# Sliding-window attention, pooling mixer, stick-breaking and differential attention, feed-forward layers

A Trainium2 kernel in Tile, and a series of changes to it. Each change is traced through the code, then its result is given.

The kernel keeps activations transposed, as eight [128, 512] fp32 tiles of `x`, and runs every linear layer, in `lin` or in the mix of `pool_layer`, as three matmuls per 128-row slice over high and low parts, accumulated in one PSUM bank. Weights stream through `wst`, `whi` and `wlo`; ScalarE makes the high part and VectorE the low part. Scratch for each layer lives in a pool opened by `phase` and closed after it, beside the constants in `cp` and the kept tags in `sp_`. `x` is released and reloaded with `hold_x` around the `swa` and `sb` phases to make room. Semaphores and slot releases are derived from the tiles' reads and writes, so a tile waits for a slot of its tag until every access to the earlier holder is done.

## The inputs

The reference program's inputs, by name, type and shape:

~~~text
x: float32 [1, 512, 1024]
norm_g: float32 [2, 1024]
attn_w_in: float32 [1, 1024, 2560]
attn_sinks: float32 [1, 16]
attn_w_out: float32 [1, 1024, 1024]
pool_w_in: float32 [1, 1024, 2048]
pool_w_mix: float32 [1, 4, 256, 256]
pool_scale: float32 [1, 1024]
pool_w_out: float32 [1, 1024, 1024]
final_g: float32 [1024]
w_in_2: float32 [2, 1024, 3072]
w_o_2: float32 [2, 1024, 1024]
attn_norm_2: float32 [2, 1024]
subln_norm_2: float32 [2, 128]
lam_q1_2: float32 [2, 64]
lam_k1_2: float32 [2, 64]
lam_q2_2: float32 [2, 64]
lam_k2_2: float32 [2, 64]
mlp_norm_2: float32 [2, 1024]
w_ff1_2: float32 [2, 1024, 4096]
w_ff2_2: float32 [2, 4096, 1024]
final_norm_2: float32 [1024]
~~~

## The kernel

This version passes the check below.

~~~python
import math
from contextlib import ExitStack, contextmanager
import concourse.bass as bass
import concourse.tile as tile
from concourse import mybir
from concourse._compat import with_exitstack
F32 = mybir.dt.float32
F32R = mybir.dt.float32r
AF = mybir.ActivationFunctionType
ALU = mybir.AluOpType
PSUM = bass.MemoryType.PSUM
KEPT = ("wst", "whi", "wlo", "t", "ev", "ssa", "sh", "sl", "rstd")
P = 128
NT = 5
S = 512
KT = 8
EPS = 1e-6
DEPTH = 2
POOL_WINDOWS = (2, 4, 8, 16)
LAM_INIT = [0.8 - 0.6 * math.exp(-0.3 * l) for l in range(DEPTH)]
C_NORM = 0
C_FINAL = 16
C_ATTN = 24
C_MLP = 40
C_FNORM = 56
C_SCALE = 64
C_SUBLN = 72
N_COLS = 74
@with_exitstack
def two_blocks_kernel(ctx: ExitStack, tc: tile.TileContext, a, out):
    nc = tc.nc
    ctr = [0]
    cp = ctx.enter_context(tc.tile_pool(name="cp", bufs=1))
    sp_ = ctx.enter_context(tc.tile_pool(name="sp", bufs=2))
    pp = ctx.enter_context(tc.tile_pool(name="pp", bufs=1, space=PSUM))
    where = {}
    @contextmanager
    def phase(name, *tags):
        with tc.tile_pool(name=name, bufs=1, reuse_waits="tile") as pool:
            old = dict(where)
            where.update({t: pool for t in tags or (None,)})
            yield
            where.clear()
            where.update(old)
    def sb(shape, dt, tag, bufs):
        ctr[0] += 1
        pool = sp_ if tag in KEPT or tag[:2] in ("xh", "xl") else where.get(tag) or where[None]
        return pool.tile(shape, dt, tag=tag, name=f"{tag}_{ctr[0]}", bufs=bufs)
    def const(shape, dt, tag):
        return cp.tile(shape, dt, tag=tag, name=tag)
    def bank(tag, bufs, shape=(P, 512)):
        ctr[0] += 1
        return pp.tile(list(shape), F32, tag=tag, name=f"{tag}_{ctr[0]}", bufs=bufs)
    def f32(ap):
        return ap.bitcast(F32)
    def mm(o, l, r, start, stop):
        nc.tensor.matmul(o, lhsT=l, rhs=r, start=start, stop=stop, skip_group_check=True)
    def weights(src, nk=KT):
        with tc.high_priority():
            st = sb([P, KT, P], F32, "wst", 2)
            nc.sync.dma_start(st[:, :nk, :], src)
            hi = sb([P, KT, P], F32R, "whi", 3)
            nc.scalar.activation(hi[:, :nk, :], st[:, :nk, :], AF.Copy)
            lo = sb([P, KT, P], F32R, "wlo", 3)
            nc.vector.tensor_sub(lo[:, :nk, :], st[:, :nk, :], f32(hi[:, :nk, :]))
        return hi, lo
    def lin(src, xh, xl):
        nk = len(xh)
        hi, lo = weights(src, nk)
        ps = bank("lin", 2)
        for k in range(nk):
            mm(ps, hi[:, k, :], xh[k], k == 0, False)
            mm(ps, hi[:, k, :], xl[k], False, False)
            mm(ps, lo[:, k, :], xh[k], False, k == nk - 1)
        return ps
    x = []
    def hold_x(name, src):
        ctr[0] += 1
        pool = tc.alloc_tile_pool(name=name, bufs=1, side="right", reuse_waits="tile")
        x.clear()
        for k in range(KT):
            t = pool.tile([P, S], F32, tag=f"x{k}", name=f"{name}_{k}")
            (nc.scalar if k % 2 else nc.gpsimd).dma_start(t, src[k])
            x.append(t)
        return pool
    dpool = ctx.enter_context(tc.tile_pool(name="dram", bufs=1, space=bass.MemoryType.DRAM))
    def rows(v):
        return [v[k * P:(k + 1) * P, :] for k in range(KT)]
    def spill(k, kept):
        t = dpool.tile([P, S], F32, tag=f"xd{len(kept)}_{ctr[0]}", name=f"xd{len(kept)}_{ctr[0]}")
        nc.gpsimd.dma_start(t, x[k])
        kept.append(t)
    xpool = hold_x("x_in", rows(a["x"]))
    par = const([P, N_COLS], F32, "par")
    nc.scalar.dma_start(par, a["par"])
    sinks = const([P, 16], F32, "sinks")
    nc.scalar.dma_start(sinks, a["sinks"])
    lamv = sb([P, DEPTH * 4, 64], F32, "t", NT)
    nc.gpsimd.dma_start(lamv, a["lamv"])
    sq = const([P, 4, P], F32, "sq")
    nc.gpsimd.dma_start(sq, a["sq"])
    ident = sq[:, 0, :]
    sqr = const([P, 3, P], F32R, "sqr")
    nc.vector.tensor_copy(sqr, sq[:, 1:4, :])
    ones, ntri, nones = sqr[:, 0, :], sqr[:, 1, :], sqr[:, 2, :]
    msb = const([P, P], F32, "msb")
    nc.gpsimd.dma_start(msb, a["msb"])
    inv = const([P, 4, 16], F32, "inv")
    nc.gpsimd.dma_start(inv, a["inv"])
    one = const([P, 1], F32, "one")
    nc.vector.memset(one, 1.0)
    zero = const([P, 1], F32, "zero")
    nc.vector.memset(zero, 0.0)
    nsinks = const([P, 16], F32, "nsinks")
    nc.vector.tensor_scalar(nsinks, sinks, -1.0, None, op0=ALU.mult)
    hscale = const([P, 8], F32, "hscale")
    nc.vector.tensor_scalar(hscale, par[:, C_SCALE:C_SCALE + 8], 0.5, None, op0=ALU.mult)
    gsub = const([P, DEPTH], F32, "gsub")
    for l in range(DEPTH):
        nc.vector.tensor_scalar(gsub[:, l:l + 1], par[:, C_SUBLN + l:C_SUBLN + l + 1],
                                1.0 - LAM_INIT[l], None, op0=ALU.mult)
    nlam = const([P, DEPTH], F32, "nlam")
    ldot = const([P, DEPTH * 2], F32, "ldot")
    for l in range(DEPTH):
        for m in range(2):
            j = sb([P, S], F32, "t", NT)[:, 0:64]
            nc.vector.tensor_tensor_reduce(
                out=j, in0=lamv[:, l * 4 + 2 * m, :], in1=lamv[:, l * 4 + 2 * m + 1, :],
                scale=1.0, scalar=0.0, op0=ALU.mult, op1=ALU.add,
                accum_out=ldot[:, l * 2 + m:l * 2 + m + 1])
    lexp = const([P, DEPTH * 2], F32, "lexp")
    nc.scalar.activation(lexp, ldot, AF.Exp)
    for l in range(DEPTH):
        nc.vector.scalar_tensor_tensor(nlam[:, l:l + 1], lexp[:, 2 * l + 1:2 * l + 2], -LAM_INIT[l],
                                       lexp[:, 2 * l:2 * l + 1], op0=ALU.add, op1=ALU.subtract)
    def split(src, tagh, tagl, bufs, shape, hi_eng=None, lo_eng=None):
        bh, bl = bufs if isinstance(bufs, tuple) else (bufs, bufs)
        h = sb(shape, F32R, tagh, bh)
        if hi_eng is None or hi_eng is nc.scalar:
            nc.scalar.activation(h, src, AF.Copy)
        else:
            hi_eng.tensor_copy(h, src)
        lo = sb(shape, F32R, tagl, bl)
        (lo_eng or nc.vector).tensor_sub(lo, src, f32(h))
        return h, lo
    class Norm:
        def __init__(self):
            self.h, self.l, self.acc = [], [], {}
        def square(self, key, k, src):
            if k == 0:
                self.acc[key] = sb([P, S], F32, "ssa", 1) if key == "a" else sb([P, S], F32, "t", NT)
                self.last = nc.scalar.activation(self.acc[key], src, AF.Square)
            else:
                t = sb([P, S], F32, "t", NT)
                self.last = nc.scalar.activation(t, src, AF.Square)
                e = nc.vector if k >= KT - 2 else nc.gpsimd
                e.tensor_add(self.acc[key], self.acc[key], t)
        def scaled(self, k, src, gcol):
            h = sb([P, S], F32R, f"xh{k}", 1)
            nc.scalar.activation(h, src, AF.Copy, scale=gcol)
            lo = sb([P, S], F32R, f"xl{k}", 1)
            nc.vector.scalar_tensor_tensor(lo, src, gcol, f32(h), op0=ALU.mult, op1=ALU.subtract)
            self.h.append(h)
            self.l.append(lo)
        def total(self, key):
            return colsum(self.acc[key])
    def colsum(src):
        h, lo = split(src, "sh", "sl", 1, [P, S])
        ps = bank("tr", 1)
        mm(ps, ones, h, True, False)
        mm(ps, ones, lo, False, True)
        return ps
    nosync = mybir.DependencyInfo(mybir.DependencyClass.NoSync, mybir.DependencyReason.DATA)
    acts = {}
    def order(later, earlier):
        tc.add_manual_dep(later.ins, earlier.ins.name, nosync, reason="table")
    def exp_ln_table(after):
        load = nc.scalar.preload_act_table_set("natural_log_exp_and_others")
        if after is not None:
            order(load, after)
        acts["load"] = load
    def rsqrt(v, tag, bufs=2):
        y = sb([P, S], F32, "t", NT)
        ln = nc.scalar.activation(y, v, AF.Ln)
        if "load" in acts:
            order(ln, acts.pop("load"))
        nc.scalar.activation(y, y, AF.Exp, scale=-0.5)
        b = sb([P, S], F32, "t", NT)
        nc.scalar.activation(b, y, AF.Square)
        nc.vector.scalar_tensor_tensor(b, b, -0.5, v, op0=ALU.mult, op1=ALU.mult)
        r = sb([P, S], F32, tag, bufs)
        nc.vector.scalar_tensor_tensor(r, b, 1.5, y, op0=ALU.add, op1=ALU.mult)
        return r
    def rstd(ps, n, tag="rstd", bufs=2):
        v = sb([P, S], F32, "t", NT)
        nc.vector.tensor_scalar(v, ps, 1.0 / n, EPS, op0=ALU.mult, op1=ALU.add)
        return rsqrt(v, tag, bufs)
    def evac(ps, r, tag="ev", bufs=4):
        t = sb([P, S], F32, tag, bufs)
        nc.vector.tensor_mul(t, ps, r)
        return t
    def stack(src, p0, tag, bufs):
        o0 = 64 - p0
        t = sb([P, S], F32R, tag, bufs)
        nc.scalar.activation(t[p0:p0 + 64, :], src[p0:p0 + 64, :], AF.Copy)
        nc.vector.tensor_sub(t[o0:o0 + 64, :], src[p0:p0 + 64, :], f32(t[p0:p0 + 64, :]))
        return t
    def doubled(src, p0, tagh, tagl, bufs):
        o0 = 64 - p0
        h = sb([P, S], F32R, tagh, bufs)
        lo = sb([P, S], F32R, tagl, bufs)
        s = src[p0:p0 + 64, :]
        nc.scalar.activation(h[p0:p0 + 64, :], s, AF.Copy)
        nc.scalar.activation(h[o0:o0 + 64, :], s, AF.Copy)
        nc.vector.tensor_sub(lo[p0:p0 + 64, :], s, f32(h[p0:p0 + 64, :]))
        nc.vector.tensor_sub(lo[o0:o0 + 64, :], s, f32(h[p0:p0 + 64, :]))
        return h, lo
    def to_tokens(src):
        ps = bank("tr", 1, (P, 4, P))
        for b in range(4):
            nc.tensor.transpose(ps[:, b, :], src[:, b * P:(b + 1) * P], ident)
        return ps
    def v_pair(src, tag, bufs):
        ps = to_tokens(src)
        res = []
        for h in range(2):
            t = sb([P, 4, P], F32R, tag, bufs)
            nc.scalar.activation(t[:, :, 0:64], ps[:, :, h * 64:h * 64 + 64], AF.Copy)
            nc.vector.tensor_sub(t[:, :, 64:128], ps[:, :, h * 64:h * 64 + 64], f32(t[:, :, 0:64]))
            res.append(t)
        return res
    def silu2(z):
        t = sb([P, S], F32, "tnh", 2)
        nc.scalar.activation(t, z, AF.Tanh, scale=0.5)
        nc.vector.scalar_tensor_tensor(t, t, 1.0, z, op0=ALU.add, op1=ALU.mult)
        return t
    def add_to_x(k, ps):
        nc.vector.tensor_add(x[k], x[k], ps)
    def norm_into(col, after=None):
        n = Norm()
        def prep(k):
            if col is not None:
                n.scaled(k, x[k], par[:, col + k:col + k + 1])
            n.square("a", k, x[k])
        return n, prep
    def out_half(w, half, th, tl, after=None):
        for j in range(KT):
            add_to_x(j, lin(w[j][:, half * 4:half * 4 + 4, :], th[half * 4:half * 4 + 4],
                            tl[half * 4:half * 4 + 4]))
            if after is not None:
                after(j)
    def swa_block(g, n, Q, kh, kl, v, O, mswa):
        nk = 1 if n == 0 else 2
        w = nk * P
        k0 = (n + 1) * P - w
        negm = sb([P, 4], F32, "negm", 3)
        den = sb([P, 4], F32, "den", 3)
        pt = sb([P, 4, 256], F32, "p", 2)
        for pr in range(2):
            ps = bank("sc", 3, (P, 2, 256))
            for e in range(2):
                q = Q[2 * pr + e][:, n * P:(n + 1) * P]
                mm(ps[:, e, :w], q, kh[:, k0:k0 + w], True, False)
                mm(ps[:, e, :w], q, kl[:, k0:k0 + w], False, True)
            for e in range(2):
                j = 2 * pr + e
                nc.vector.tensor_tensor_reduce(
                    out=pt[:, j, :w], in0=ps[:, e, :w], in1=mswa[:, 256 - w:], scale=-0.125,
                    scalar=nsinks[:, 4 * g + j:4 * g + j + 1], op0=ALU.add, op1=ALU.min,
                    accum_out=negm[:, j:j + 1])
        for j in range(4):
            nc.scalar.activation(pt[:, j, :w], pt[:, j, :w], AF.Exp, scale=-1.0,
                                 bias=negm[:, j:j + 1], accum_out=den[:, j:j + 1])
        es = sb([P, 4], F32, "es", 3)
        nc.vector.tensor_add(es, sinks[:, 4 * g:4 * g + 4], negm)
        nc.scalar.activation(es, es, AF.Exp)
        nc.vector.tensor_add(den, den, es)
        nc.vector.reciprocal(den, den)
        for j in range(4):
            e = nc.vector if j % 2 else nc.gpsimd
            e.tensor_scalar(pt[:, j, :w], pt[:, j, :w], den[:, j:j + 1], None, op0=ALU.mult)
        pv = bank("pv", 2)
        for b in range(nk):
            tr = bank("tr", 1)
            for j in range(4):
                nc.tensor.transpose(tr[:, j * P:(j + 1) * P], pt[:, j, b * P:(b + 1) * P], ident)
            h, lo = split(tr, "pth", "ptl", 2, [P, S])
            vb = v[:, n - nk + 1 + b, :]
            mm(pv, vb, h, b == 0, False)
            mm(pv, vb, lo, False, b == nk - 1)
        pv4 = pv.rearrange("p (t e q) -> p t e q", t=2, e=2)
        tmp = sb([P, 2, P], F32, "pvt", 2)
        nc.scalar.activation(tmp[0:64], pv4[64:128, :, 0, :], AF.Copy)
        nc.scalar.activation(tmp[64:128], pv4[0:64, :, 1, :], AF.Copy)
        c = slice(n * P, (n + 1) * P)
        nc.vector.tensor_add(O[0:64, :, c], pv4[0:64, :, 0, :], tmp[0:64])
        nc.vector.tensor_add(O[64:128, :, c], pv4[64:128, :, 1, :], tmp[64:128])
    def swa_layer(nrm, r, prep):
        win = a["attn_in"]
        oh, ol = [], []
        with phase("swa"):
            mswa = sb([P, 256], F32, "mswa", 1)
            nc.gpsimd.dma_start(mswa, a["mswa"])
            for i in range(2):
                kf = evac(lin(win[8 + i], nrm.h, nrm.l), r)
                K = [doubled(kf, p0, "pkh", "pkl", 4) for p0 in (0, 64)]
                V = v_pair(evac(lin(win[10 + i], nrm.h, nrm.l), r), "v", 4)
                for g in (2 * i, 2 * i + 1):
                    Q = []
                    for t in range(2):
                        qf = evac(lin(win[2 * g + t], nrm.h, nrm.l), r)
                        Q += [stack(qf, p0, "qs", 8) for p0 in (0, 64)]
                    O = sb([P, 2, S], F32, "o", 2)
                    for n in range(4):
                        swa_block(g, n, Q, *K[g % 2], V[g % 2], O, mswa)
                    for t in range(2):
                        A = silu2(evac(lin(win[12 + 2 * g + t], nrm.h, nrm.l), r))
                        og = sb([P, S], F32, "og", 2)
                        nc.vector.scalar_tensor_tensor(og, O[:, t, :], 0.5, A, op0=ALU.mult, op1=ALU.mult)
                        h, lo = split(og, "uh", "ul", 8, [P, S])
                        oh.append(h)
                        ol.append(lo)
        yield
        out_half(a["attn_out"], 0, oh, ol)
        out_half(a["attn_out"], 1, oh, ol, prep)
    def pool_layer(nrm, r, after):
        pin = a["pool_in"]
        oh, ol = [], []
        mixw = None
        for g in range(4):
            w = POOL_WINDOWS[g]
            th, tl = [], []
            for i in range(2):
                ps = lin(pin[2 * g + i], nrm.h, nrm.l)
                u = sb([P, 16 + S], F32, "u", 2)
                nc.gpsimd.memset(u[:, 0:16], 0.0)
                nc.vector.tensor_mul(u[:, 16:], ps, r)
                s, sh, c = u, 1, 0
                while sh < w:
                    t = sb([P, 16 + S], F32, "ws", 3)
                    c += sh
                    nc.gpsimd.tensor_add(t[:, c:], s[:, c:], s[:, c - sh:16 + S - sh])
                    s = t
                    sh *= 2
                pz = sb([P, S], F32, "pz", 2)
                nc.vector.scalar_tensor_tensor(pz, s[:, 16:], 1.0 / w, u[:, 16:],
                                               op0=ALU.mult, op1=ALU.subtract)
                e = sb([P, 16], F32, "pe", 2)
                nc.vector.tensor_mul(e, s[:, 16:32], inv[:, g, :])
                nc.vector.tensor_sub(pz[:, 0:16], e, u[:, 16:32])
                h, lo = split(pz, "pth", "ptl", 4, [P, S])
                th.append(h)
                tl.append(lo)
            A = [silu2(evac(lin(pin[8 + 2 * g + i], nrm.h, nrm.l), r)) for i in range(2)]
            if g % 2 == 0:
                mixw = weights(a["mix"][g // 2])
            for d in range(2):
                ps = bank("lin", 2)
                for k in range(2):
                    c = (g % 2) * 4 + d * 2 + k
                    mm(ps, mixw[0][:, c, :], th[k], k == 0, False)
                    mm(ps, mixw[0][:, c, :], tl[k], False, False)
                    mm(ps, mixw[1][:, c, :], th[k], False, k == 1)
                og = sb([P, S], F32, "og", 2)
                f = 2 * g + d
                nc.vector.scalar_tensor_tensor(og, ps, hscale[:, f:f + 1], A[d], op0=ALU.mult, op1=ALU.mult)
                h, lo = split(og, "uh", "ul", 8, [P, S])
                oh.append(h)
                ol.append(lo)
        for k in range(KT):
            add_to_x(k, lin(a["pool_out"][k], oh, ol))
            after(k)
    def sb_head(KS, QH, QL, vt, p0, O):
        sph, spl, wh, wl = {}, {}, {}, {}
        for kt in range(3, -1, -1):
            c0 = kt * P
            n = S - c0
            yield
            z = bank("sc", 3)
            kb = KS[:, c0:c0 + P]
            mm(z[:, :n], kb, QH[:, c0:], True, False)
            mm(z[:, :n], kb, QL[:, c0:], False, False)
            nc.vector.tensor_add(z[:, :P], z[:, :P], msb)
            t = sb([P, S], F32, "sbt", 3)
            nc.scalar.activation(t[:, :n], z[:, :n], AF.Abs)
            nc.scalar.activation(t[:, :n], t[:, :n], AF.Exp, scale=-1.0)
            nc.scalar.activation(t[:, :n], t[:, :n], AF.Ln, bias=one)
            nc.vector.scalar_tensor_tensor(t[:, :n], z[:, :n], 0.0, t[:, :n], op0=ALU.max, op1=ALU.add)
            sph[kt], spl[kt] = split(t[:, :n], f"sph{kt}", f"spl{kt}", 2, [P, n], hi_eng=nc.vector)
            mm(z[:, :n], ntri, sph[kt], False, False)
            mm(z[:, :n], ntri, spl[kt], False, kt == 3)
            for k2 in range(kt + 1, 4):
                o = (k2 - kt) * P
                mm(z[:, o:n], nones, sph[k2], False, False)
                mm(z[:, o:n], nones, spl[k2], False, k2 == 3)
            wt = sb([P, S], F32, "sbw", 2)
            nc.scalar.activation(wt[:, :n], z[:, :n], AF.Exp)
            wh[kt], wl[kt] = split(wt[:, :n], f"wh{kt}", f"wl{kt}", 2, [P, n])
        pv = bank("pv", 2)
        for kt in range(4):
            mm(pv[:, kt * P:], vt[:, kt, :], wh[kt], kt == 0, False)
            mm(pv[:, kt * P:], vt[:, kt, :], wl[kt], False, kt == 3)
        tmp = sb([P, S], F32, "sbo", 1)
        o0 = 64 - p0
        nc.scalar.activation(tmp[p0:p0 + 64], pv[o0:o0 + 64], AF.Copy)
        nc.vector.tensor_add(O[p0:p0 + 64], pv[p0:p0 + 64], tmp[p0:p0 + 64])
    def roped(ps, cs):
        r = sb([P, S], F32, "rot", 1)
        for q in range(4):
            s0 = (q ^ 1) * 32
            nc.scalar.activation(r[q * 32:q * 32 + 32], ps[s0:s0 + 32], AF.Copy)
        t = evac(ps, cs[:, 0, :])
        nc.gpsimd.tensor_mul(r, r, cs[:, 1, :])
        nc.vector.tensor_add(t, t, r)
        return t
    def df_head(KS, QH, QL, vh, vl, mdf, l):
        pth = sb([P, 4, S], F32R, "dph", 1)
        ptl = sb([P, 4, S], F32R, "dpl", 1)
        for qt in range(4):
            n = (qt + 1) * P
            negm = sb([P, 2], F32, "dnm", 3)
            den = sb([P, 2], F32, "dden", 3)
            e2 = sb([P, 2, S], F32, "p", 2)
            for m in range(2):
                ps = bank("sc", 3)
                mm(ps[:, :n], QH[m][:, qt * P:(qt + 1) * P], KS[m][:, :n], True, False)
                mm(ps[:, :n], QL[m][:, qt * P:(qt + 1) * P], KS[m][:, :n], False, True)
                nc.vector.tensor_tensor_reduce(
                    out=e2[:, m, :n], in0=ps[:, :n], in1=mdf[:, S - n:], scale=-0.125, scalar=3.0e38,
                    op0=ALU.add, op1=ALU.min, accum_out=negm[:, m:m + 1])
                nc.scalar.activation(e2[:, m, :n], e2[:, m, :n], AF.Exp, scale=-1.0,
                                     bias=negm[:, m:m + 1], accum_out=den[:, m:m + 1])
            nc.vector.reciprocal(den, den)
            nc.vector.tensor_mul(den[:, 1:2], den[:, 1:2], nlam[:, l:l + 1])
            nc.vector.tensor_scalar(e2[:, 1, :n], e2[:, 1, :n], den[:, 1:2], None, op0=ALU.mult)
            nc.vector.scalar_tensor_tensor(e2[:, 0, :n], e2[:, 0, :n], den[:, 0:1], e2[:, 1, :n],
                                           op0=ALU.mult, op1=ALU.add)
            tr = bank("tr", 1, (P, 4, P))
            for kt in range(qt + 1):
                nc.tensor.transpose(tr[:, kt, :], e2[:, 0, kt * P:(kt + 1) * P], ident)
            c = slice(qt * P, (qt + 1) * P)
            nc.scalar.activation(pth[:, 0:qt + 1, c], tr[:, 0:qt + 1, :], AF.Copy)
            nc.vector.tensor_sub(ptl[:, 0:qt + 1, c], tr[:, 0:qt + 1, :], f32(pth[:, 0:qt + 1, c]))
        pv = bank("pv", 2)
        for kt in range(4):
            c0 = kt * P
            mm(pv[:, c0:], vh[:, kt, :], pth[:, kt, c0:], kt == 0, False)
            mm(pv[:, c0:], vh[:, kt, :], ptl[:, kt, c0:], False, False)
            mm(pv[:, c0:], vl[:, kt, :], pth[:, kt, c0:], False, kt == 3)
        sq_ = sb([P, S], F32, "dsq", 1)
        nc.scalar.activation(sq_, pv, AF.Square)
        r = rstd(colsum(sq_), P, "drs", 1)
        o = sb([P, S], F32, "dsq", 1)
        nc.vector.scalar_tensor_tensor(o, pv, gsub[:, l:l + 1], r, op0=ALU.mult, op1=ALU.mult)
        return split(o, "dh", "dl", 4, [P, S])
    def together(*gens):
        gens = list(gens)
        while gens:
            gens = [g for g in gens if next(g, gens) is not gens]
    def mixer_layer(l, nrm, r, prep):
        w2 = a["w_in2"][l]
        xh, xl = nrm.h, nrm.l
        oh, ol = [], []
        with phase(f"sb{l}"):
            r8 = sb([P, S], F32, "r8", 1)
            nc.vector.tensor_scalar(r8, r, 0.125, None, op0=ALU.mult)
            for i in range(4):
                vv = v_pair(evac(lin(w2[8 + i], xh, xl), r), "v", 4)
                kf = evac(lin(w2[4 + i], xh, xl), r)
                KS = [stack(kf, p0, "qs", 4) for p0 in (0, 64)]
                qf = evac(lin(w2[i], xh, xl), r8)
                QQ = [doubled(qf, p0, "pkh", "pkl", 4) for p0 in (0, 64)]
                O = sb([P, S], F32, "o", 2)
                together(*[sb_head(KS[h], QQ[h][0], QQ[h][1], vv[h], h * 64, O) for h in range(2)])
                h, lo = split(O, "uh", "ul", 4, [P, S])
                oh.append(h)
                ol.append(lo)
        yield
        with phase(f"df{l}"):
            mdf = sb([P, S], F32, "mdf", 1)
            nc.gpsimd.dma_start(mdf, a["mdf"])
            cs = sb([P, 2, S], F32, "cs", 1)
            nc.gpsimd.dma_start(cs, a["rope"])
            for j in range(2):
                nc.gpsimd.tensor_mul(cs[:, j, :], cs[:, j, :], r)
            for i in range(4):
                kf = roped(lin(w2[16 + i], xh, xl), cs)
                KS = [stack(kf, p0, "qs", 3) for p0 in (0, 64)]
                qf = roped(lin(w2[12 + i], xh, xl), cs)
                QQ = [doubled(qf, p0, "pkh", "pkl", 3) for p0 in (0, 64)]
                tr = to_tokens(evac(lin(w2[20 + i], xh, xl), r))
                vh, vl = split(tr, "v", "vl", (2, 2), [P, 4, P])
                h, lo = df_head(KS, [q[0] for q in QQ], [q[1] for q in QQ], vh, vl, mdf, l)
                oh.append(h)
                ol.append(lo)
            out_half(a["w_o2"][l], 0, oh, ol)
            out_half(a["w_o2"][l], 1, oh, ol, prep)
    def ff_layer(l, nrm, r, after):
        def ff1(c, j, U):
            ps = lin(a["w_ff1"][l][8 * c + j], nrm.h, nrm.l)
            t = sb([P, S], F32, "ev", 4)
            nc.vector.scalar_tensor_tensor(t, ps, 0.0, r, op0=ALU.max, op1=ALU.mult)
            h = sb([P, S], F32R, "uh", 11)
            nc.scalar.activation(h, t, AF.Square)
            t2 = sb([P, S], F32, "ev", 4)
            nc.gpsimd.tensor_mul(t2, t, t)
            lo = sb([P, S], F32R, "ul", 11)
            nc.vector.tensor_sub(lo, t2, f32(h))
            U.append((h, lo))
        U = []
        for j in range(KT):
            ff1(0, j, U)
        for c in range(4):
            Un = []
            if c < 3:
                ff1(c + 1, 0, Un)
            for j in range(KT):
                add_to_x(j, lin(a["w_ff2"][l][c][j], [u[0] for u in U], [u[1] for u in U]))
                if c == 3:
                    after(j)
            if c < 3:
                for j in range(1, KT):
                    ff1(c + 1, j, Un)
            U = Un
    exp_ln_table(None)
    nrm, prep = norm_into(C_NORM)
    for k in range(KT):
        prep(k)
    r = rstd(nrm.total("a"), 1024)
    xpool.release()
    with phase("swa_out", "uh", "ul"):
        nxt, prep = norm_into(C_NORM + 8)
        g = swa_layer(nrm, r, prep)
        next(g)
        xpool = hold_x("x_in2", rows(a["x"]))
        next(g, None)
    nrm = nxt
    exp_ln_table(nrm.last)
    r = rstd(nrm.total("a"), 1024)
    nxt = Norm()
    def boundary(k):
        nxt.square("a", k, x[k])
        nc.gpsimd.tensor_scalar(x[k], x[k], par[:, C_FINAL + k:C_FINAL + k + 1], None, op0=ALU.mult)
        nxt.scaled(k, x[k], par[:, C_ATTN + k:C_ATTN + k + 1])
        nxt.square("b", k, x[k])
    with phase("pool"):
        pool_layer(nrm, r, boundary)
    nrm = nxt
    exp_ln_table(nrm.last)
    rf = rstd(nrm.total("a"), 1024)
    v2 = sb([P, S], F32, "t", NT)
    nc.scalar.activation(v2, rf, AF.Square)
    nc.vector.scalar_tensor_tensor(v2, nrm.total("b"), 1.0 / 1024, v2, op0=ALU.mult, op1=ALU.mult)
    nc.vector.tensor_scalar(v2, v2, EPS, None, op0=ALU.add)
    r2 = rsqrt(v2, "t", NT)
    r = sb([P, S], F32, "rstd", 2)
    nc.vector.tensor_mul(r, r2, rf)
    xd = []
    for k in range(KT):
        nc.gpsimd.tensor_mul(x[k], x[k], rf)
        spill(k, xd)
    for l in range(DEPTH):
        xpool.release()
        with phase(f"mix{l}", "uh", "ul"):
            nxt, prep = norm_into(C_MLP + 8 * l)
            g = mixer_layer(l, nrm, r, prep)
            next(g)
            xpool = hold_x(f"xm{l}", xd)
            next(g, None)
        nrm = nxt
        r = rstd(nrm.total("a"), 1024)
        xd = []
        with phase(f"ff{l}"):
            nxt, prep = norm_into(C_ATTN + 8 if l == 0 else None)
            def after(k):
                prep(k)
                if l == 0:
                    spill(k, xd)
            ff_layer(l, nrm, r, after)
        nrm = nxt
        r = rstd(nrm.total("a"), 1024)
    for k in range(KT):
        o = sb([P, S], F32, "ev", 4)
        nc.vector.scalar_tensor_tensor(o, x[k], par[:, C_FNORM + k:C_FNORM + k + 1], r,
                                       op0=ALU.mult, op1=ALU.mult)
        (nc.sync, nc.scalar, nc.gpsimd)[k % 3].dma_start(out[k * P:(k + 1) * P, :], o)
    xpool.release()
def _constants():
    import numpy as np
    i = np.arange(P)
    sq = np.zeros((P, 4, P), np.float32)
    sq[:, 0, :] = np.eye(P)
    sq[:, 1, :] = 1.0
    sq[:, 2, :] = np.where(i[:, None] >= i[None, :], -1.0, 0.0)
    sq[:, 3, :] = -1.0
    kj = np.arange(256)
    diff = i[:, None] + P - kj[None, :]
    mswa = np.where((diff >= 0) & (diff < P), 0.0, -1.0e30).astype(np.float32)
    mdf = np.zeros((P, S), np.float32)
    mdf[0:64, S - 64:] = -1.0e30
    msb = np.where(i[:, None] < i[None, :], 0.0, -1.0e30).astype(np.float32)
    fr = np.float32(1.0) / np.float32(10000.0) ** (np.arange(0, 64, 2, dtype=np.float32) / np.float32(64))
    ang = np.arange(S, dtype=np.float32)[None, :] * fr.astype(np.float32)[:, None]
    cos = np.cos(ang.astype(np.float64)).astype(np.float32)
    sin = np.sin(ang.astype(np.float64)).astype(np.float32)
    rope = np.stack([np.concatenate([cos] * 4), np.concatenate([-sin, sin, -sin, sin])], axis=1)
    inv = np.zeros((P, 4, 16), np.float32)
    for g, w in enumerate(POOL_WINDOWS):
        inv[:, g, :] = (1.0 / np.minimum(np.arange(1, 17), w))[None, :]
    return {"sq": sq, "mswa": mswa, "mdf": mdf, "msb": msb,
            "rope": np.ascontiguousarray(rope, dtype=np.float32), "inv": inv}
def kernel(x, norm_g, attn_w_in, attn_sinks, attn_w_out, pool_w_in, pool_w_mix, pool_scale,
           pool_w_out, final_g, w_in_2, w_o_2, attn_norm_2, subln_norm_2, lam_q1_2, lam_k1_2,
           lam_q2_2, lam_k2_2, mlp_norm_2, w_ff1_2, w_ff2_2, final_norm_2):
    import numpy as np
    import concourse.bacc as bacc
    from concourse.bass_utils import run_bass_kernel_spmd
    def tiles(w):
        w = np.asarray(w)
        k, f = w.shape
        return np.ascontiguousarray(w.reshape(k // P, P, f // P, P).transpose(2, 1, 0, 3))
    def cols(v):
        return np.asarray(v).reshape(-1, P).T
    arrays = dict(_constants())
    arrays["x"] = np.ascontiguousarray(np.asarray(x)[0].T)
    arrays["attn_in"] = tiles(attn_w_in[0])
    arrays["attn_out"] = tiles(attn_w_out[0])
    arrays["pool_in"] = tiles(pool_w_in[0])
    arrays["mix"] = np.ascontiguousarray(
        np.asarray(pool_w_mix)[0].reshape(2, 2, 2, P, 2, P).transpose(0, 3, 1, 4, 2, 5).reshape(2, P, 8, P))
    arrays["pool_out"] = tiles(pool_w_out[0])
    arrays["w_in2"] = np.stack([tiles(w_in_2[l]) for l in range(DEPTH)])
    arrays["w_o2"] = np.stack([tiles(w_o_2[l]) for l in range(DEPTH)])
    arrays["w_ff1"] = np.stack([tiles(w_ff1_2[l]) for l in range(DEPTH)])
    arrays["w_ff2"] = np.stack([
        np.stack([tiles(w_ff2_2[l][c * 1024:(c + 1) * 1024]) for c in range(4)]) for l in range(DEPTH)])
    arrays["par"] = np.ascontiguousarray(np.concatenate(
        [cols(norm_g), cols(final_g), cols(attn_norm_2), cols(mlp_norm_2), cols(final_norm_2),
         cols(pool_scale), cols(subln_norm_2)], axis=1))
    arrays["sinks"] = np.ascontiguousarray(np.broadcast_to(np.asarray(attn_sinks), (P, 16)))
    lam = np.stack([np.asarray(v) for v in (lam_q1_2, lam_k1_2, lam_q2_2, lam_k2_2)], axis=1).reshape(1, 8, 64)
    arrays["lamv"] = np.ascontiguousarray(np.broadcast_to(lam, (P, 8, 64)))
    nc = bacc.Bacc("TRN2", target_bir_lowering=False, num_devices=1)
    feeds, aps = {}, {}
    for name, v in arrays.items():
        feeds[f"in_{name}_dram"] = v
        aps[name] = nc.dram_tensor(f"in_{name}_dram", v.shape, mybir.dt.from_np(v.dtype),
                                   kind="ExternalInput").ap()
    out = nc.dram_tensor("out_0_dram", (1024, S), F32, kind="ExternalOutput").ap()
    with tile.TileContext(nc) as tc:
        two_blocks_kernel(tc, aps, out)
    r = run_bass_kernel_spmd(nc, [feeds], core_ids=[0])
    return np.ascontiguousarray(r.results[0]["out_0_dram"].T)[None]
~~~

## The check

Each version is built for the chip and then run in the instruction-level simulator with its race detector on. The run must end, and the outputs must be finite and agree with the reference within bounds. A version can fail by a data race (a PSUM bank conflict among them), a semaphore race, a deadlock, NaN or inf, wrong values, a read of memory that it has not written, or a refusal by the build. The simulator fills memory that was never written with NaN and refuses most reads of bytes that still belong to an earlier tile. Tile gives a tile its slot at its first write; tiles of one tag take their slots in the order in which the code first writes them, while other ready work may be reordered; a deadlock over slots is found when the kernel is built.

## Change 1, to the kernel above

~~~diff
--- before.py
+++ after.py
@@ -397,9 +397,9 @@
             nc.scalar.activation(wt[:, :n], z[:, :n], AF.Exp)
             wh[kt], wl[kt] = split(wt[:, :n], f"wh{kt}", f"wl{kt}", 2, [P, n])
         pv = bank("pv", 2)
-        for kt in range(4):
-            mm(pv[:, kt * P:], vt[:, kt, :], wh[kt], kt == 0, False)
-            mm(pv[:, kt * P:], vt[:, kt, :], wl[kt], False, kt == 3)
+        for kt in range(3, -1, -1):
+            mm(pv[:, kt * P:], vt[:, kt, :], wh[kt], kt == 3, False)
+            mm(pv[:, kt * P:], vt[:, kt, :], wl[kt], False, kt == 0)
         tmp = sb([P, S], F32, "sbo", 1)
         o0 = 64 - p0
         nc.scalar.activation(tmp[p0:p0 + 64], pv[o0:o0 + 64], AF.Copy)
~~~

The change reverses the loop over `kt` that accumulates `pv` in `sb_head`, moving the start flag to `kt == 3` and the stop flag to `kt == 0`. Two things are to be checked: whether columns of `pv` outside the starting matmul's slice are overwritten, not added to, at their first later write, and whether the `wh`/`wl` tiles of both interleaved heads stay held until their reads.

`pv` is [128, 512] fp32, one whole 2 KiB bank. The first matmul now writes `pv[:, 384:]` with start set, and `vt[:, kt, :]` has 128 columns, so all four quadrants are written. The Trainium skill's page "PSUM — Partial Sum Buffer" says this clears the written bits of the whole bank over those quadrants; a later matmul without the flag overwrites where a bit is clear and adds where it is set. So `wh[2]` overwrites columns 256–383 and adds to 384–511, `wh[1]` overwrites 128–255, and `wh[0]` overwrites 0–127. Each `wl[kt]` adds. Column block q collects `kt` = 0..q, the same terms as the ascending loop.

Tags `wh0`–`wh3` and `wl0`–`wl3` have two slots each. A head writes one tile of each, and `together` runs two heads, so a pair exactly fills the slots. A tile of the next pair waits for the `pv` matmuls of an earlier head, and those read only `vt`, written before the head runs, and tiles that this head already wrote. Every tile is held through its read.

Verdict: it passes the check.

Result: the version passed the check.

## Change 2, to the kernel above

~~~diff
--- before.py
+++ after.py
@@ -103,6 +103,8 @@
     sqr = const([P, 3, P], F32R, "sqr")
     nc.vector.tensor_copy(sqr, sq[:, 1:4, :])
     ones, ntri, nones = sqr[:, 0, :], sqr[:, 1, :], sqr[:, 2, :]
+    mswa = const([P, 256], F32, "mswa")
+    nc.gpsimd.dma_start(mswa, a["mswa"])
     msb = const([P, P], F32, "msb")
     nc.gpsimd.dma_start(msb, a["msb"])
     inv = const([P, 4, 16], F32, "inv")
@@ -230,7 +232,7 @@
             res.append(t)
         return res
     def silu2(z):
-        t = sb([P, S], F32, "tnh", 2)
+        t = sb([P, S], F32, "at", 4)
         nc.scalar.activation(t, z, AF.Tanh, scale=0.5)
         nc.vector.scalar_tensor_tensor(t, t, 1.0, z, op0=ALU.add, op1=ALU.mult)
         return t
@@ -249,7 +251,7 @@
                             tl[half * 4:half * 4 + 4]))
             if after is not None:
                 after(j)
-    def swa_block(g, n, Q, kh, kl, v, O, mswa):
+    def swa_block(g, n, Q, kh, kl, v, O):
         nk = 1 if n == 0 else 2
         w = nk * P
         k0 = (n + 1) * P - w
@@ -299,8 +301,6 @@
         win = a["attn_in"]
         oh, ol = [], []
         with phase("swa"):
-            mswa = sb([P, 256], F32, "mswa", 1)
-            nc.gpsimd.dma_start(mswa, a["mswa"])
             for i in range(2):
                 kf = evac(lin(win[8 + i], nrm.h, nrm.l), r)
                 K = [doubled(kf, p0, "pkh", "pkl", 4) for p0 in (0, 64)]
@@ -312,10 +312,10 @@
                         Q += [stack(qf, p0, "qs", 8) for p0 in (0, 64)]
                     O = sb([P, 2, S], F32, "o", 2)
                     for n in range(4):
-                        swa_block(g, n, Q, *K[g % 2], V[g % 2], O, mswa)
+                        swa_block(g, n, Q, *K[g % 2], V[g % 2], O)
                     for t in range(2):
                         A = silu2(evac(lin(win[12 + 2 * g + t], nrm.h, nrm.l), r))
-                        og = sb([P, S], F32, "og", 2)
+                        og = sb([P, S], F32, "at", 4)
                         nc.vector.scalar_tensor_tensor(og, O[:, t, :], 0.5, A, op0=ALU.mult, op1=ALU.mult)
                         h, lo = split(og, "uh", "ul", 8, [P, S])
                         oh.append(h)
@@ -342,7 +342,7 @@
                     nc.gpsimd.tensor_add(t[:, c:], s[:, c:], s[:, c - sh:16 + S - sh])
                     s = t
                     sh *= 2
-                pz = sb([P, S], F32, "pz", 2)
+                pz = sb([P, S], F32, "at", 4)
                 nc.vector.scalar_tensor_tensor(pz, s[:, 16:], 1.0 / w, u[:, 16:],
                                                op0=ALU.mult, op1=ALU.subtract)
                 e = sb([P, 16], F32, "pe", 2)
@@ -361,7 +361,7 @@
                     mm(ps, mixw[0][:, c, :], th[k], k == 0, False)
                     mm(ps, mixw[0][:, c, :], tl[k], False, False)
                     mm(ps, mixw[1][:, c, :], th[k], False, k == 1)
-                og = sb([P, S], F32, "og", 2)
+                og = sb([P, S], F32, "at", 4)
                 f = 2 * g + d
                 nc.vector.scalar_tensor_tensor(og, ps, hscale[:, f:f + 1], A[d], op0=ALU.mult, op1=ALU.mult)
                 h, lo = split(og, "uh", "ul", 8, [P, S])
@@ -381,7 +381,7 @@
             mm(z[:, :n], kb, QH[:, c0:], True, False)
             mm(z[:, :n], kb, QL[:, c0:], False, False)
             nc.vector.tensor_add(z[:, :P], z[:, :P], msb)
-            t = sb([P, S], F32, "sbt", 3)
+            t = sb([P, S], F32, "at", 5)
             nc.scalar.activation(t[:, :n], z[:, :n], AF.Abs)
             nc.scalar.activation(t[:, :n], t[:, :n], AF.Exp, scale=-1.0)
             nc.scalar.activation(t[:, :n], t[:, :n], AF.Ln, bias=one)
@@ -393,19 +393,19 @@
                 o = (k2 - kt) * P
                 mm(z[:, o:n], nones, sph[k2], False, False)
                 mm(z[:, o:n], nones, spl[k2], False, k2 == 3)
-            wt = sb([P, S], F32, "sbw", 2)
+            wt = sb([P, S], F32, "at", 5)
             nc.scalar.activation(wt[:, :n], z[:, :n], AF.Exp)
             wh[kt], wl[kt] = split(wt[:, :n], f"wh{kt}", f"wl{kt}", 2, [P, n])
         pv = bank("pv", 2)
         for kt in range(4):
             mm(pv[:, kt * P:], vt[:, kt, :], wh[kt], kt == 0, False)
             mm(pv[:, kt * P:], vt[:, kt, :], wl[kt], False, kt == 3)
-        tmp = sb([P, S], F32, "sbo", 1)
+        tmp = sb([P, S], F32, "at", 5)
         o0 = 64 - p0
         nc.scalar.activation(tmp[p0:p0 + 64], pv[o0:o0 + 64], AF.Copy)
         nc.vector.tensor_add(O[p0:p0 + 64], pv[p0:p0 + 64], tmp[p0:p0 + 64])
     def roped(ps, cs):
-        r = sb([P, S], F32, "rot", 1)
+        r = sb([P, S], F32, "at", 3)
         for q in range(4):
             s0 = (q ^ 1) * 32
             nc.scalar.activation(r[q * 32:q * 32 + 32], ps[s0:s0 + 32], AF.Copy)
@@ -447,10 +447,10 @@
             mm(pv[:, c0:], vh[:, kt, :], pth[:, kt, c0:], kt == 0, False)
             mm(pv[:, c0:], vh[:, kt, :], ptl[:, kt, c0:], False, False)
             mm(pv[:, c0:], vl[:, kt, :], pth[:, kt, c0:], False, kt == 3)
-        sq_ = sb([P, S], F32, "dsq", 1)
+        sq_ = sb([P, S], F32, "at", 3)
         nc.scalar.activation(sq_, pv, AF.Square)
-        r = rstd(colsum(sq_), P, "drs", 1)
-        o = sb([P, S], F32, "dsq", 1)
+        r = rstd(colsum(sq_), P, "at", 3)
+        o = sb([P, S], F32, "at", 3)
         nc.vector.scalar_tensor_tensor(o, pv, gsub[:, l:l + 1], r, op0=ALU.mult, op1=ALU.mult)
         return split(o, "dh", "dl", 4, [P, S])
     def together(*gens):
~~~

The change puts several scratch tags of four phases under one tag, `at`, with a slot count per phase, and moves `mswa` into the constant pool `cp`. Two things are to be checked: whether three `at` slots cover the lifetimes of `sq_`, `r` and `o` in `df_head`, and whether every phase, `df` with `x` resident included, fits SBUF with `mswa` held throughout.

In `df_head`, `sq_` is read by the two operations of `split` inside `colsum`. `r` is written at the end of `rsqrt`, which starts from that column sum, so `sq_` is finished by then. `o` reads `pv` and `r`. Two of the three are live together, and each `r` of `roped` ends at `nc.vector.tensor_add(t, t, r)`. Three slots cover them.

Bytes per partition, with small tiles padded to 32: `cp` held 5024, and `mswa` adds 256 × 4, making 5.90625 KiB. `sp_` holds 92 KiB, `uh` and `ul` of the mix phase 16, `x` 16: together 129.90625. The df pool needs `mdf` 2, `cs` 4, `at` 6, `qs` 6, `pkh`/`pkl` 12, `v`/`vl` 8, `dph`/`dpl` 16, `p` 8, `dh`/`dl` 16, and 192 bytes for `dnm` and `dden`: 78.1875 KiB. The sum is 208.09375 KiB. The Trainium skill's page "SBUF — State Buffer" leaves 224 − 16 = 208 KiB. The earlier phases reach 204.1875 KiB in swa, so `df0` is the first pool that cannot be placed.

Verdict: the build refuses it.

Result: the version was refused by the build.

~~~text
ValueError: Not enough space for pool "df0" with 78.1875 kb per partition, max_allocated=0 in MemoryType.SB. There was 77.9375 kb per partition left
  Pool allocated at kernel.py:39
  line 651, in kernel: two_blocks_kernel(tc, aps, out)
~~~

## Change 3, to the kernel above

~~~diff
--- before.py
+++ after.py
@@ -315,7 +315,7 @@
                         swa_block(g, n, Q, *K[g % 2], V[g % 2], O, mswa)
                     for t in range(2):
                         A = silu2(evac(lin(win[12 + 2 * g + t], nrm.h, nrm.l), r))
-                        og = sb([P, S], F32, "og", 2)
+                        og = sb([P, S], F32, "at", 4)
                         nc.vector.scalar_tensor_tensor(og, O[:, t, :], 0.5, A, op0=ALU.mult, op1=ALU.mult)
                         h, lo = split(og, "uh", "ul", 8, [P, S])
                         oh.append(h)
@@ -342,7 +342,7 @@
                     nc.gpsimd.tensor_add(t[:, c:], s[:, c:], s[:, c - sh:16 + S - sh])
                     s = t
                     sh *= 2
-                pz = sb([P, S], F32, "pz", 2)
+                pz = sb([P, S], F32, "at", 4)
                 nc.vector.scalar_tensor_tensor(pz, s[:, 16:], 1.0 / w, u[:, 16:],
                                                op0=ALU.mult, op1=ALU.subtract)
                 e = sb([P, 16], F32, "pe", 2)
~~~

The change gives `og` in `swa_layer` and `pz` in `pool_layer` the tag `at` with four slots each, leaving `tnh` and the other `og` as they were. Two things are to be checked: whether the `swa` and `pool` phases each fit SBUF beside the tiles already resident, and whether each `at` slot is released by its `split` before a later tile needs it.

`phase("swa")` opens after `xpool.release()`, so it stands beside `cp`, `sp_` and the `uh`/`ul` pool. Per partition, with small tiles padded to 32 bytes, `cp` takes 5024 bytes, `sp_` 92 KiB, `uh` and `ul` 16 KiB each: 128.90625 KiB. The swa pool takes `mswa` 1, `pkh` and `pkl` 8 each, `v` 8, `qs` 16, `o` 8, `tnh` 4, `at` 4 × 2 = 8, `p` 8, `pth` and `ptl` 4 each, `pvt` 2, and 288 bytes for `negm`, `den` and `es`: 79.28125 KiB. The total is 208.1875 KiB, where the Trainium skill's page "SBUF — State Buffer" leaves 224 − 16 = 208. With `og` at two slots the total was 204.1875.

The pool phase grows to 74.4375 KiB; with 96.90625 kept and 16 of `x` it reaches 187.34375 and fits. Each `og` and `pz` is last read by the two operations of its `split`, which need no later `at` tile, so releases follow code order. The swa pool has no room, and the build stops there.

Verdict: the build refuses it.

Result: the version was refused by the build.

~~~text
ValueError: Not enough space for pool "swa" with 79.28125 kb per partition, max_allocated=0 in MemoryType.SB. There was 78.9375 kb per partition left
  Pool allocated at kernel.py:39
  line 651, in kernel: two_blocks_kernel(tc, aps, out)
~~~

## Change 4, to the kernel above

~~~diff
--- before.py
+++ after.py
@@ -230,7 +230,7 @@
             res.append(t)
         return res
     def silu2(z):
-        t = sb([P, S], F32, "tnh", 2)
+        t = sb([P, S], F32, "at", 4)
         nc.scalar.activation(t, z, AF.Tanh, scale=0.5)
         nc.vector.scalar_tensor_tensor(t, t, 1.0, z, op0=ALU.add, op1=ALU.mult)
         return t
@@ -315,7 +315,7 @@
                         swa_block(g, n, Q, *K[g % 2], V[g % 2], O, mswa)
                     for t in range(2):
                         A = silu2(evac(lin(win[12 + 2 * g + t], nrm.h, nrm.l), r))
-                        og = sb([P, S], F32, "og", 2)
+                        og = sb([P, S], F32, "at", 4)
                         nc.vector.scalar_tensor_tensor(og, O[:, t, :], 0.5, A, op0=ALU.mult, op1=ALU.mult)
                         h, lo = split(og, "uh", "ul", 8, [P, S])
                         oh.append(h)
@@ -342,7 +342,7 @@
                     nc.gpsimd.tensor_add(t[:, c:], s[:, c:], s[:, c - sh:16 + S - sh])
                     s = t
                     sh *= 2
-                pz = sb([P, S], F32, "pz", 2)
+                pz = sb([P, S], F32, "at", 4)
                 nc.vector.scalar_tensor_tensor(pz, s[:, 16:], 1.0 / w, u[:, 16:],
                                                op0=ALU.mult, op1=ALU.subtract)
                 e = sb([P, 16], F32, "pe", 2)
@@ -361,7 +361,7 @@
                     mm(ps, mixw[0][:, c, :], th[k], k == 0, False)
                     mm(ps, mixw[0][:, c, :], tl[k], False, False)
                     mm(ps, mixw[1][:, c, :], th[k], False, k == 1)
-                og = sb([P, S], F32, "og", 2)
+                og = sb([P, S], F32, "at", 4)
                 f = 2 * g + d
                 nc.vector.scalar_tensor_tensor(og, ps, hscale[:, f:f + 1], A[d], op0=ALU.mult, op1=ALU.mult)
                 h, lo = split(og, "uh", "ul", 8, [P, S])
@@ -381,7 +381,7 @@
             mm(z[:, :n], kb, QH[:, c0:], True, False)
             mm(z[:, :n], kb, QL[:, c0:], False, False)
             nc.vector.tensor_add(z[:, :P], z[:, :P], msb)
-            t = sb([P, S], F32, "sbt", 3)
+            t = sb([P, S], F32, "at", 5)
             nc.scalar.activation(t[:, :n], z[:, :n], AF.Abs)
             nc.scalar.activation(t[:, :n], t[:, :n], AF.Exp, scale=-1.0)
             nc.scalar.activation(t[:, :n], t[:, :n], AF.Ln, bias=one)
@@ -393,19 +393,19 @@
                 o = (k2 - kt) * P
                 mm(z[:, o:n], nones, sph[k2], False, False)
                 mm(z[:, o:n], nones, spl[k2], False, k2 == 3)
-            wt = sb([P, S], F32, "sbw", 2)
+            wt = sb([P, S], F32, "at", 5)
             nc.scalar.activation(wt[:, :n], z[:, :n], AF.Exp)
             wh[kt], wl[kt] = split(wt[:, :n], f"wh{kt}", f"wl{kt}", 2, [P, n])
         pv = bank("pv", 2)
         for kt in range(4):
             mm(pv[:, kt * P:], vt[:, kt, :], wh[kt], kt == 0, False)
             mm(pv[:, kt * P:], vt[:, kt, :], wl[kt], False, kt == 3)
-        tmp = sb([P, S], F32, "sbo", 1)
+        tmp = sb([P, S], F32, "at", 5)
         o0 = 64 - p0
         nc.scalar.activation(tmp[p0:p0 + 64], pv[o0:o0 + 64], AF.Copy)
         nc.vector.tensor_add(O[p0:p0 + 64], pv[p0:p0 + 64], tmp[p0:p0 + 64])
     def roped(ps, cs):
-        r = sb([P, S], F32, "rot", 1)
+        r = sb([P, S], F32, "at", 3)
         for q in range(4):
             s0 = (q ^ 1) * 32
             nc.scalar.activation(r[q * 32:q * 32 + 32], ps[s0:s0 + 32], AF.Copy)
@@ -447,10 +447,10 @@
             mm(pv[:, c0:], vh[:, kt, :], pth[:, kt, c0:], kt == 0, False)
             mm(pv[:, c0:], vh[:, kt, :], ptl[:, kt, c0:], False, False)
             mm(pv[:, c0:], vl[:, kt, :], pth[:, kt, c0:], False, kt == 3)
-        sq_ = sb([P, S], F32, "dsq", 1)
+        sq_ = sb([P, S], F32, "at", 3)
         nc.scalar.activation(sq_, pv, AF.Square)
-        r = rstd(colsum(sq_), P, "drs", 1)
-        o = sb([P, S], F32, "dsq", 1)
+        r = rstd(colsum(sq_), P, "at", 3)
+        o = sb([P, S], F32, "at", 3)
         nc.vector.scalar_tensor_tensor(o, pv, gsub[:, l:l + 1], r, op0=ALU.mult, op1=ALU.mult)
         return split(o, "dh", "dl", 4, [P, S])
     def together(*gens):
~~~

The change replaces the scratch tags `tnh`, `og`, `pz`, `sbt`, `sbw`, `sbo`, `rot`, `dsq` and `drs` by one tag, `at`, with three to five slots per phase. Two things are to be checked: whether four slots in `pool_layer` serve `pz`, both tiles of `A` and `og` without a circular wait, and whether five serve the two `sb_head` generators and three serve `df_head`.

Per `g`, `pool_layer` first writes six `at` tiles in code order: two `pz`, two of `A`, two `og`. The first four fill the slots. A `pz` slot is freed by its `split`, which needs `pth` and `ptl` slots: four each, two per `g`, freed by the mix matmuls of two groups earlier. So `og` gets its slot. `A[d]` is freed once `og` is written, and `og` by its `split` into `uh` and `ul`, eight slots for eight tiles. Every wait points to earlier code, so no circle closes.

In `sb_head`, `wt` reads `z` after the matmuls with `sph[kt]` and `spl[kt]`, both made from `t`; `tmp` follows the splits of every `wt`. A head thus needs one live slot, and two heads have five. In `df_head`, `r` follows the column sum of `sq_`, and of these three tiles only `r` and `o` overlap; each `r` of `roped` ends at its `tensor_add`, so three slots are enough.

`at` takes 8, 8, 10 and 6 KiB in swa, pool, sb and df, where the old tags took 8, 12, 12 and 6, so no phase grows.

Verdict: it passes the check.

Result: the version passed the check.

## Change 5, to the kernel above

~~~diff
--- before.py
+++ after.py
@@ -361,7 +361,7 @@
                     mm(ps, mixw[0][:, c, :], th[k], k == 0, False)
                     mm(ps, mixw[0][:, c, :], tl[k], False, False)
                     mm(ps, mixw[1][:, c, :], th[k], False, k == 1)
-                og = sb([P, S], F32, "og", 2)
+                og = sb([P, S], F32, "at", 4)
                 f = 2 * g + d
                 nc.vector.scalar_tensor_tensor(og, ps, hscale[:, f:f + 1], A[d], op0=ALU.mult, op1=ALU.mult)
                 h, lo = split(og, "uh", "ul", 8, [P, S])
~~~

The change renames the tag of `og` in `pool_layer` from `og` to `at` and raises its slot count from two to four. Two things are to be checked: whether the `pool` phase fits SBUF with the added slots beside `x`, `uh`, `ul` and the kept tiles, and whether each `og` keeps its slot until both reads in `split` are done.

`phase("pool")` names no tags, so `uh` and `ul` fall into its own pool. Per partition it takes `u` 2 × 2112 bytes, `ws` 3 × 2112, `pe` 128, `pz` 4 KiB, `pth` and `ptl` 8 each, `tnh` 4, `at` 4 × 2 = 8, `uh` and `ul` 16 each: 74.4375 KiB. Beside it stand `cp` with 5024 bytes, `sp_` with 92 KiB and `x` with 16. The sum is 187.34375 KiB of the 208 that 224 KiB less 16 KiB of descriptor scratch leave, so the phase fits.

Each `og` is written by VectorE from `ps`, `hscale` and `A[d]`. Its readers are the two operations of `split`: the ScalarE copy into `h` and the VectorE `tensor_sub` into `lo`. The slot is released only after both. No other line of this phase uses `at`, so eight `og` tiles share four slots, and the fifth waits on the reads of the first. Those reads write `uh` and `ul`, which have eight slots each for eight tiles and never wait for reuse here. The release always comes.

Verdict: it passes the check.

Result: the version passed the check.
